# A change to a kernel

A Trainium2 kernel in Tile for eight cores. Each change is traced through the code before it is run; then its result is given, and at the end why.

## The inputs

From the reference program:

~~~python
D_MODEL = 1024
BATCH = 1
SEQ = 1024
DEPTH = 2
CHUNK = 64
Q_BLOCK = 128
HEAD_DIM = 64
NEG_INF = -1e30
LN_EPS = 1e-5
RMS_EPS = 1e-6
MLA_HEADS = 8
MLA_Q_RANK = 384
MLA_KV_RANK = 256
MLA_NOPE = 64
MLA_ROPE = 32
MLA_V = 64
ROPE_THETA = 10000.0
SWA_HEADS = 8
SWA_KV_HEADS = 2
SWA_WINDOW = 128
SWA_LEFT_CHUNKS = SWA_WINDOW // CHUNK
FOX_HEADS = 8
CK_HEADS = 8
CK_LEFT_CHUNKS = 8
REL_MAX = 256
REL_TABLE = REL_MAX + CHUNK
D_FF = -(-8 * D_MODEL // (3 * 256)) * 256
DEEPNORM_ALPHA = (2 * DEPTH) ** 0.25
DEEPNORM_BETA = (8 * DEPTH) ** -0.25
AB_SPLITS = (MLA_Q_RANK, MLA_KV_RANK, MLA_ROPE, SWA_HEADS * HEAD_DIM, SWA_KV_HEADS * HEAD_DIM, SWA_KV_HEADS * HEAD_DIM)
CD_SPLITS = (FOX_HEADS * HEAD_DIM,) * 3 + (FOX_HEADS,) + (CK_HEADS * HEAD_DIM,) * 3
AB_MIX = MLA_HEADS * MLA_V + SWA_HEADS * HEAD_DIM
CD_MIX = (FOX_HEADS + CK_HEADS) * HEAD_DIM
kernel_name = 'hybrid_chunk_causal_mla_swa_fox_relpos_deepnorm'
_drawn_inputs = setup_float32
def setup_float32(seed: int = 0) -> dict:
    key = jax.random.key(0)
    ks = jax.random.split(key, 20)
    ne, no = (DEPTH + 1) // 2, DEPTH // 2
    f32 = jnp.float32
    def normal(k, shape, scale):
        return jax.random.normal(k, shape, f32) * scale
    def gain(k, shape):
        return 1.0 + normal(k, shape, 0.02)
    return {
        'x': normal(ks[0], (BATCH, SEQ, D_MODEL), 1.0),
        'ab_w_in': normal(ks[1], (ne, D_MODEL, sum(AB_SPLITS)), D_MODEL ** -0.5),
        'ab_q_norm': gain(ks[2], (ne, MLA_Q_RANK)),
        'ab_w_uq': normal(ks[3], (ne, MLA_Q_RANK, MLA_HEADS * (MLA_NOPE + MLA_ROPE)), MLA_Q_RANK ** -0.5),
        'ab_kv_norm': gain(ks[4], (ne, MLA_KV_RANK)),
        'ab_w_ukv': normal(ks[5], (ne, MLA_KV_RANK, MLA_HEADS * (MLA_NOPE + MLA_V)), MLA_KV_RANK ** -0.5),
        'ab_sinks': normal(ks[6], (ne, SWA_HEADS), 0.5),
        'ab_w_out': normal(ks[7], (ne, AB_MIX, D_MODEL), DEEPNORM_BETA * AB_MIX ** -0.5),
        'cd_w_in': normal(ks[8], (no, D_MODEL, sum(CD_SPLITS)), D_MODEL ** -0.5),
        'cd_b_forget': jax.random.uniform(ks[9], (no, FOX_HEADS), dtype=f32, minval=1.0, maxval=5.0),
        'cd_rel_bias': normal(ks[10], (no, REL_TABLE, CK_HEADS), 0.2),
        'cd_w_out': normal(ks[11], (no, CD_MIX, D_MODEL), DEEPNORM_BETA * CD_MIX ** -0.5),
        'ln1_g': gain(ks[12], (DEPTH, D_MODEL)),
        'ln1_b': normal(ks[13], (DEPTH, D_MODEL), 0.02),
        'ffn_w_gate': normal(ks[14], (DEPTH, D_MODEL, D_FF), D_MODEL ** -0.5),
        'ffn_w_up': normal(ks[15], (DEPTH, D_MODEL, D_FF), D_MODEL ** -0.5),
        'ffn_w_down': normal(ks[16], (DEPTH, D_FF, D_MODEL), DEEPNORM_BETA * D_FF ** -0.5),
        'ln2_g': gain(ks[17], (DEPTH, D_MODEL)),
        'ln2_b': normal(ks[18], (DEPTH, D_MODEL), 0.02),
    }
def setup_float32(seed=0):
    import zlib
    import numpy as np
    out = dict(_drawn_inputs(seed))
    spreads = {}
    factors = {'ab_q_norm': 8.0, 'ab_kv_norm': 8.0, 'ab_sinks': 74.785, 'cd_rel_bias': 8.0}
    for name, (base, spread) in spreads.items():
        noise = np.random.default_rng([zlib.crc32(name.encode()), seed]).standard_normal(out[name].shape)
        drawn = base * np.exp(spread * noise) if base else spread * noise
        out[name] = jnp.asarray(drawn.astype(out[name].dtype))
    for name, factor in factors.items():
        out[name] = (out[name] * factor).astype(out[name].dtype)
    return out
def setup_inputs():
    return {k: jnp.asarray(v).astype(jnp.bfloat16) for k, v in setup_float32(0).items()}
~~~

## The kernel

This version passes the check below. Parts that the changes do not touch are left out, as marked.

~~~python
import numpy as np
import ml_dtypes
from concourse import bass, mybir
from concourse.masks import make_identity
from concourse.replica_groups import CoreAddress, get_dma_mask_from_physical, logical_to_physical_core_id
BF = mybir.dt.bfloat16
F32 = mybir.dt.float32
FH = mybir.dt.float16
ACT = mybir.ActivationFunctionType
ALU = mybir.AluOpType
AX = mybir.AxisListType
NEG = -1e30
ALPHA = float(4 ** 0.25)
ALL8 = ("core_a", "core_b", "hbm")
GROUPS = [list(range(8))]
def input_shard_spec():
    return {
        "x": (None, ALL8, None),
        "ab_sinks": (None, ALL8),
        "cd_b_forget": (None, ALL8),
        "cd_rel_bias": (None, None, ALL8),
    }
def _bf(a):
    return np.ascontiguousarray(np.asarray(a, np.float32).astype(ml_dtypes.bfloat16))
def _f32(a):
    return np.ascontiguousarray(np.asarray(a, np.float32))
# ... lines 27 to 51 left out
def kernel(tc, ins, outs):
# ... lines 53 to 59 left out
    cscr = nc.dram_tensor("c_scr", [1024], F32)
    fscr = nc.dram_tensor("rel_scr", [768], BF)
    pid = nc.sync.partition_id()
    from contextlib import ExitStack, nullcontext
    es = ExitStack()
    with es:
        cst = es.enter_context(tc.sbuf_pool(name="cst", bufs=1))
# ... lines 67 to 69 left out
        wk = es.enter_context(tc.sbuf_pool(name="wk", bufs=2))
        ps = es.enter_context(tc.psum_pool(name="ps", bufs=2))
        def psA():
            return ps.tile([128, 1024], F32, name="psA", tag="A")
        def psB():
            return ps.tile([128, 512], F32, name="psB", tag="B")
        def psC():
            return ps.tile([128, 512], F32, name="psC", tag="C")
        def psBb():
            return ps.tile([128, 8, 128], BF, name="psBb", tag="B")
        def psBh():
            return ps.tile([128, 8, 128], FH, name="psBh", tag="B")
        def psCh():
            return ps.tile([128, 8, 128], FH, name="psCh", tag="C")
        def warm(n, p=None):
            p = psA()[:, 0:512] if p is None else p
            for _ in range(n):
                tc.keep_in_program_order(nc.tensor.matmul(p, ident[:], wsrc[:], start=True, stop=True))
        def gate(inst, ev):
            tc.add_manual_dep(inst.ins, ev.ins.name, mybir.DependencyInfo(mybir.DependencyClass.Sync, mybir.DependencyReason.DATA), reason="load after send")
        def load(dst, src, ev=None):
            d = nc.sync.dma_start(out=dst, in_=src)
            if ev is not None:
                gate(d, ev)
            return d
        def load_wout(src, ev):
            t = wp.tile([128, 8, 1024], BF, name="wo", tag="wo")
            v = src.rearrange("(two r p) f -> two p r f", two=2, p=64)
            load(t[0:64], v[0], ev)
            return t, lambda e: load(t[64:128], v[1], e)
        def load_gu(layer, ev):
            t = wp.tile([128, 8, 512], BF, name="wgu", tag="wgu")
            for i, nm in enumerate(("ffn_w_gate", "ffn_w_up")):
                load(t[:, :, 256 * i:256 * i + 256], ins[nm][layer].rearrange("(k p) f -> p k f", p=128)[:, :, bass.ds(pid * 256, 256)], ev)
            return t
        def load_gul(layer, evs, t=None, h0=0, sel=(0, 1)):
            if t is None:
                t = wp.tile([128, 8, 1536], BF, name="wgul", tag="wgul")
            for h, ev in enumerate(evs, h0):
                for i in sel:
                    nm = ("ffn_w_gate", "ffn_w_up")[i]
                    c = 768 * h + 384 * i
                    load(t[:, :, c:c + 384], ins[nm][layer].rearrange("(k p) f -> p k f", p=128)[:, :, 2048 + 384 * h:2432 + 384 * h], ev)
            return t
        def load_wd(layer, i, ev):
            w = ins["ffn_w_down"][layer]
            if i == 2:
                t = wp.tile([128, 6, 1024], BF, name="wd2", tag="wd2")
                v = w[2048:2816].rearrange("(r p) d -> p r d", p=128)
            else:
                t = wp.tile([128, 8, 1024], BF, name=f"wd{i}", tag=f"wd{i}")
                v = w[0:2048].rearrange("(r i p) d -> i p r d", i=2, p=128)[i]
            for h in range(4 - i // 2):
                load(t[:, 2 * h:2 * h + 2], v[:, 2 * h:2 * h + 2], ev)
            return t
        x_own = act.tile([128, 1024], BF, name="x_own", tag="xo")
        nc.sync.dma_start(out=x_own[:], in_=ins["x"][0])
        ident = cst.tile([128, 128], BF, name="ident")
        make_identity(nc, ident[:])
        wsrc = cst.tile([128, 512], BF, name="wsrc")
        nc.vector.memset(wsrc[:], 0.5)
        identh = cst.tile([128, 128], FH, name="identh")
        make_identity(nc, identh[:])
        identf = cst.tile([128, 128], F32, name="identf")
        make_identity(nc, identf[:])
        win = ins["ab_w_in"][0].rearrange("(k p) f -> p k f", p=128)
        fa = wp.tile([128, 8192], BF, name="fa", tag="wd1")
        fb = wp.tile([128, 8192], BF, name="fb", tag="wd2")
        fc = wp.tile([128, 8192], BF, name="fc", tag="wd0")
        def part(t, off, kk, nn):
            return t[:, off:off + kk * nn].rearrange("p (k f) -> p k f", k=kk)
# ... lines 141 to 145 left out
        vrow = cst.tile([69, 128], BF, name="vrow")
        load(vrow[64:67, :], ins["ab_q_norm"][0].rearrange("(k p) -> k p", p=128))
        load(vrow[67:69, :], ins["ab_kv_norm"][0].rearrange("(k p) -> k p", p=128))
        for i, nm in enumerate(("ln1_g", "ln1_b", "ln2_g", "ln2_b")):
# ... lines 150 to 152 left out
        ropet = cst.tile([128, 64], F32, name="ropet")
# ... lines 154 to 156 left out
        swab = cst.tile([128, 256], BF, name="swab")
        load(swab[:], swa_d[bass.ds(pid, 1)].rearrange("o p f -> (o p) f"))
        sinkc = cst.tile([128, 1], BF, name="sinkc")
        load(sinkc[:], ins["ab_sinks"][0:1, 0:1].to_broadcast([128, 1]))
        bfc = cst.tile([128, 896], BF, name="bfc")
        mla_mask, fox_mask = bfc[:, 0:128], bfc[:, 128:256]
        ck_mask = bfc[:, 256:896]
        mone = cst.tile([128, 1], F32, name="mone")
        nc.gpsimd.memset(mone[:], -1.0)
        mhalf = cst.tile([128, 2], F32, name="mhalf")
        nc.vector.memset(mhalf[:], -0.5)
        onesb = cst.tile([128, 1], BF, name="onesb")
        nc.vector.memset(onesb[:], 1.0)
        def late_consts(ev):
            bfor = cst.tile([128, 1], BF, name="bfor")
            load(bfor[:], ins["cd_b_forget"][0:1, 0:1].to_broadcast([128, 1]), ev)
            f32c = cst.tile([128, 256], F32, name="f32c")
            load(f32c[:], f32c_d[:, :], ev)
            frow = cst.tile([1, 768], BF, name="frow")
            load(frow[:, 64:384], ins["cd_rel_bias"].rearrange("o t h -> o (t h)"), ev)
            nc.gpsimd.tensor_copy(frow[:, 0:64], frow[:, 64:65].to_broadcast([1, 64]))
            nc.gpsimd.tensor_copy(frow[:, 384:768], frow[:, 383:384].to_broadcast([1, 384]))
            return bfor, f32c[:, 0:128], f32c[:, 128:256], frow
        def chunk_bias(frow):
            load(fscr[:].rearrange("(o f) -> o f", o=1), frow[:])
            hank = cst.tile([128, 640], BF, name="hank")
            base = fscr[:]
            load(hank[:], bass.AP(base.tensor, base.offset, [[1, 128], [1, 640]]))
            ckb = cst.tile([128, 640], F32, name="ckb")
            nc.gpsimd.tensor_tensor(out=ckb[:], in0=ck_mask, in1=hank[:, ::-1], op=ALU.subtract)
            return ckb
        r_qks = rcv.tile([64, 8, 256], BF, name="r_qks")
        r_vs = rcv.tile([128, 8, 64], BF, name="r_vs")
        r_qkm = rcv.tile([96, 8, 256], FH, name="r_qkm")
        r_vm = rcv.tile([128, 8, 64], BF, name="r_vm")
        r_o1 = rcv.tile([128, 8, 128], BF, name="r_o1")
        r_o2 = rcv.tile([128, 8, 128], BF, name="r_o2")
        r_xall = rcv.tile([128, 8192], FH, name="r_xall")
        r_x = [[r_xall[:, 2048 * (2 * h + e):2048 * (2 * h + e + 1)].rearrange("p (r f) -> p r f", r=8) for e in range(2)] for h in range(2)]
        r_out = [r_xall[:, 4096 * h:4096 * h + 4096].bitcast(BF).rearrange("p (r f) -> p r f", r=8) for h in range(2)]
        r_h = [rcv.tile([w, 8, 128], BF, name=f"r_h{i}") for i, w in enumerate((128, 128))]
        shared = [r_qks, r_vs, r_qkm, r_vm, r_o1, r_o2] + r_h + [r_xall]
        cc = es.enter_context(tc.collective(replica_groups=GROUPS, shared_outs=[t[:] for t in shared], sems=27))
        sems = iter(cc.sems)
        def a2a(dst, src):
            sem = next(sems)
            inc = cc.remote_dma_broadcast_einops(dst[:], src, remote_sem=sem, rearrange="R P S F -> S P R F")
            cc.wait_inc(sem, inc, acquire=[dst[:]])
            return cc.last_trigger
        def allg(dst, src):
            sem = next(sems)
            inc = cc.remote_dma_broadcast_einops(dst[:], src, remote_sem=sem, repeat="R p f -> S p R f")
            cc.wait_inc(sem, inc, acquire=[dst[:]])
            return cc.last_trigger
        def lnvec(which, layer, k):
            i = {"ln1_g": 0, "ln1_b": 1, "ln2_g": 2, "ln2_b": 3}[which]
            c = 16 * i + 8 * layer + k
            return vt[:, c:c + 1]
        xT = act.tile([128, 8, 128], BF, name="xT", tag="xTa")
# ... lines 216 to 224 left out
        s_qks = act.tile([64, 8, 256], BF, name="s_qks", tag="t4")
        s_vs = act.tile([128, 8, 64], BF, name="s_vs")
# ... lines 227 to 243 left out
        wo = wp.tile([128, 8, 1024], BF, name="wo", tag="wo")
        wosrc = ins["ab_w_out"][0].rearrange("(two r p) f -> two p r f", two=2, p=64)
        pv = ps.tile([128, 8, 128], BF, name="pvt", tag="C")
        nc.tensor.transpose(pv[:, 0, 0:69], vrow[:, :], ident[0:69, 0:69])
        vt = cst.tile([128, 69], F32, name="vt")
# ... lines 249 to 258 left out
        cqT = act.tile([128, 3, 128], FH, name="cqT")
        ckvT = act.tile([128, 2, 128], FH, name="ckvT")
        sqq = act.tile([128, 5, 128], BF, name="sqq")
        krs = act.tile([128, 32], F32, name="krs")
# ... lines 263 to 272 left out
        var = act.tile([128, 2], F32, name="var")
        nc.vector.tensor_scalar(out=var[:, 0:1], in0=pss[:, 0:1], scalar1=96.0 / 384, scalar2=96e-6, op0=ALU.mult, op1=ALU.add)
        nc.vector.tensor_scalar(out=var[:, 1:2], in0=pss[:, 1:2], scalar1=1.0 / 256, scalar2=1e-6, op0=ALU.mult, op1=ALU.add)
        rs = act.tile([128, 2], F32, name="rs")
        nc.gpsimd.tensor_tensor(out=rs[:], in0=var[:], in1=mhalf[:], op=ALU.pow)
        rsq, rskv = rs[:, 0:1], rs[:, 1:2]
        rsv = act.tile([128, 1], F32, name="rsv")
        nc.vector.tensor_scalar(out=rsv[:], in0=rskv, scalar1=1.0 / ALPHA, scalar2=None, op0=ALU.mult)
        k_sb = act.tile([128, 8, 96], FH, name="k_sb", tag="kq")
        q_sb = act.tile([128, 8, 96], FH, name="q_sb", tag="kqb")
        kt1 = act.tile([128, 32], F32, name="kt1")
        kt2 = act.tile([128, 32], F32, name="kt2")
# ... lines 285 to 296 left out
        s_vm = act.tile([128, 8, 64], BF, name="s_vm")
        qr1 = act.tile([128, 8, 32], F32, name="qr1")
        qr2 = act.tile([128, 8, 32], F32, name="qr2")
# ... lines 300 to 311 left out
        s_qkm = act.tile([96, 8, 256], FH, name="s_qkm", tag="t4b")
# ... lines 313 to 323 left out
        wgu = load_gu(0, g1)
# ... lines 325 to 327 left out
        negsink = cst.tile([128, 1], F32, name="negsink")
        nc.gpsimd.tensor_scalar(out=negsink[:], in0=sinkc[:], scalar1=-1.0, scalar2=None, op0=ALU.mult)
        cdv = wp.tile([128, 8, 385], BF, name="cdv", tag="cd")
        cin = ins["cd_w_in"][0].rearrange("(k p) f -> p k f", p=128)
        Ls = [act.tile([128, 257], F32, name=f"Ls{i}", tag=("hl", "xT_ring")[i], bufs=(1, 2)[i]) for i in range(2)]
        for i in range(2):
            nc.gpsimd.tensor_scalar(out=Ls[i][:, 256:257], in0=sinkc[:], scalar1=-1.0, scalar2=None, op0=ALU.mult)
        def attend(tag, b, j0, lhsT, kT, V, o_dst, negbias=None, diag=None, init=None, sink=None):
            n = (b - j0 + 1) * 128
            nb = n // 128
            S = psA()
# ... lines 339 to 342 left out
            if tag == "s":
                tc.add_manual_dep(mm.ins, mla_last.ins.name, mybir.DependencyInfo(mybir.DependencyClass.NoSync, mybir.DependencyReason.DATA), reason="latent path first")
            if diag is not None:
                nc.tensor.matmul(S[:, n - 128:n], ident[:], diag, start=False, stop=True)
            nm = wk.tile([128, 1], F32, name="nm", tag="nm", bufs=4)
            l = wk.tile([128, 1], F32, name="l", tag="l", bufs=4)
            P = wk.tile([128, 1024], BF, name="P", tag="P", bufs=3)
# ... lines 350 to 352 left out
            else:
                if sink is None:
                    L = wk.tile([128, 1024], F32, name="L", tag="L", bufs=2)
# ... lines 356 to 358 left out
                nc.vector.tensor_tensor_reduce(out=L[:, L0:L0 + n], in0=negbias, in1=S[:, 0:n], scale=1.0, scalar=(init if init is not None else 3e38), op0=ALU.add, op1=ALU.min, accum_out=nm[:])
                nc.scalar.activation(P[:, 0:m], L[:, L0:L0 + m], ACT.Exp, bias=nm[:], scale=-1.0, accum_out=l[:])
            yield
            PTp = psBb()
            for j in range(nb):
                nc.tensor.transpose(PTp[:, j, :], P[:, 128 * j:128 * j + 128], ident[:])
            PT = wk.tile([128, 8, 128], BF, name="PT", tag="PT", bufs=3)
            nc.vector.tensor_copy(PT[:, 0:nb], PTp[:, 0:nb])
            ri = wk.tile([128, 1], F32, name="ri", tag="ri", bufs=4)
            if tag in "cf" and not (tag == "f" and b < 2):
                nc.gpsimd.tensor_tensor(out=ri[:], in0=l[:], in1=mone[:], op=ALU.pow)
            else:
                nc.vector.reciprocal(ri[:], l[:])
            yield
            O = psC()
            for j in range(nb):
                nc.tensor.matmul(O[:, 0:64], PT[:, j, :], V(j0 + j), start=(j == 0), stop=(j == nb - 1))
            nc.scalar.activation(o_dst, O[:, 0:64], ACT.Copy, scale=ri[:])
        def pipeline(gens, manual=True, t0=0):
            gens = list(gens)
            engines = {mybir.EngineType.PE, mybir.EngineType.Activation, mybir.EngineType.DVE}
            with tc.manual_schedule(engines=engines) if manual else nullcontext():
                for t in range(t0, len(gens) + 3):
                    for d in (0, 2, 3):
                        if 0 <= t - d < len(gens):
                            next(gens[t - d], None)
        o_sb = act.tile([128, 8, 128], BF, name="o_sb", tag="osb")
        swa_gens = []
        for b in range(8):
            j0 = max(0, b - 1)
            swa_gens.append(attend("s", b, j0, r_qks[:, b, 0:128], lambda j, m: r_qks[:, j:j + m, 128:256], lambda j: r_vs[:, j, :], o_sb[:, b, 64:128],
                   negbias=swab[:, 128 * (j0 - b + 1):256], init=negsink[:], sink=negsink[:]))
        mla_gens = []
        for b in range(7, -1, -1):
            mla_gens.append(attend("m", b, 0, r_qkm[:, b, 0:128], lambda j, m: r_qkm[:, j:j + m, 128:256], lambda j: r_vm[:, j, :], o_sb[:, b, 0:64], diag=mla_mask))
        pipeline(swa_gens + mla_gens)
        def send_o(o_t, dst, nm):
            so = act.tile([128, 8, 128], BF, name=nm, tag="xo")
            pot = [psBb(), ps.tile([128, 8, 128], BF, name="pot", tag="C")]
            for b in range(8):
                nc.tensor.transpose(pot[b % 2][:, b // 2, :], o_t[:, b, :], ident[:])
            sov = so[:].rearrange("p (b two) t -> p two b t", two=2)
            nc.vector.tensor_copy(sov[:, 0], pot[0][:, 0:4])
            nc.scalar.copy(sov[:, 1], pot[1][:, 0:4])
            warm(5)
            return a2a(dst, so[:])
        go = send_o(o_sb, r_o1, "so1")
        wgul = load_gul(0, (g1, go))
        wd2 = load_wd(0, 2, go)
        pairf = cst.tile([128, 128], F32, name="pairf")
        for h in range(2):
            nc.gpsimd.tensor_tensor(out=pairf[:, 64 * h:64 * h + 64], in0=identf[:, 0:64], in1=identf[:, 64:128], op=ALU.add)
        nc.gpsimd.tensor_scalar(out=pairf[:], in0=pairf[:], scalar1=0.5, scalar2=None, op0=ALU.mult)
        epsr = cst.tile([128, 2], F32, name="epsr")
        nc.gpsimd.memset(epsr[:, 0:1], 0.0)
        nc.gpsimd.memset(epsr[:, 1:2], 1e-5 / ALPHA ** 2)
        class Order:
            def __init__(self):
                self.t, self.steps = 0.0, []
            def flush(self):
                while self.steps and self.steps[0][0] <= self.t:
                    self.steps.pop(0)[1]()
            def unit(self, cost, fn, *a):
                self.flush()
                fn(*a)
                self.t += cost
            def norm(self, steps):
                t = self.t
                self.steps = sorted(self.steps + [(t + d, fn) for d, fn in steps], key=lambda v: v[0])
                return t
            def idle_to(self, t):
                while self.steps and self.steps[0][0] <= t:
                    self.steps.pop(0)[1]()
                self.t = max(self.t, t)
            def done(self):
                while self.steps:
                    self.steps.pop(0)[1]()
        order = Order()
        PE_ONLY = {mybir.EngineType.PE}
        T_PAIR, T_T0, T_T1, T_END = 0.9, 2.4, 2.7, 3.4
        def z_start(z, xc):
            for k in range(4):
                for f in range(2):
                    nc.tensor.matmul(z[64 * f:64 * f + 64, 128 * k:128 * k + 128], xc(f, k), ident[:], start=(k == 0), stop=False)
        def after(inst, prev):
            tc.add_manual_dep(inst.ins, prev.ins.name, mybir.DependencyInfo(mybir.DependencyClass.NoSync, mybir.DependencyReason.DATA), reason="first half first")
        def ln_stats(z, prev=None):
            st = wk.tile([128, 6], F32, name="st", tag="st")
            bs = nc.vector.bn_stats(out=st[:], in_=z)
            if prev is not None:
                after(bs, prev)
            mv = wk.tile([128, 2], F32, name="mv", tag="mv")
            nc.vector.bn_aggr(out=mv[:], in_=st[:])
            pps = []
            def eps():
                pps.append(psB()[:, 0:2])
                nc.tensor.matmul(pps[0], pairf[:], epsr[:], start=True, stop=False)
            def pair():
                pp = pps[0]
                nc.tensor.matmul(pp, pairf[:], mv[:], start=False, stop=True)
                dm = wk.tile([128, 1], F32, name="dm", tag="dm")
                nc.vector.tensor_tensor(out=dm[:], in0=mv[:, 0:1], in1=pp[:, 0:1], op=ALU.subtract)
                ve = wk.tile([128, 1], F32, name="ve", tag="ve")
                nc.vector.scalar_tensor_tensor(out=ve[:], in0=dm[:], scalar=dm[:], in1=pp[:, 1:2], op0=ALU.mult, op1=ALU.add)
                rstd = wk.tile([128, 1], F32, name="rstd", tag="rstd")
                nc.gpsimd.tensor_tensor(out=rstd[:], in0=ve[:], in1=mhalf[:, 0:1], op=ALU.pow)
                negm = wk.tile([128, 1], F32, name="negm", tag="mean")
                nc.vector.tensor_scalar(out=negm[:], in0=pp[:, 0:1], scalar1=-1.0, scalar2=None, op0=ALU.mult)
                return negm, rstd
            return eps, pair
        def ln_T(z, xt, hf, gname, bname, layer, evs, prev=None, last=None):
            eps, pair = ln_stats(z, prev)
            zc = [wk.tile([128, 256], FH, name=f"zc{hf}{e}", tag=f"zc{hf}{e}", bufs=1) for e in range(2)]
            D = wk.tile([128, 64], FH, name=f"D{hf}", tag=f"D{hf}", bufs=1)
            def norm():
                negm, rstd = pair()
                nc.vector.tensor_scalar(out=zc[0][:], in0=z[:, 0:256], scalar1=negm[:], scalar2=None, op0=ALU.add)
                nc.scalar.activation(zc[1][:], z[:, 256:512], ACT.Identity, bias=negm[:])
                nc.vector.tensor_scalar(out=D[:], in0=pairf[:, 0:64], scalar1=rstd[:], scalar2=2.0, op0=ALU.mult, op1=ALU.mult)
            def turn(e):
                p = [psB(), psC()]
                for k in range(2):
                    for f in range(2):
                        nc.tensor.matmul(p[f][:, 64 * k:64 * k + 64], zc[e][64 * f:64 * f + 64, 128 * k:128 * k + 128], D[64 * f:64 * f + 64, :], start=True, stop=True)
                for k in range(2):
                    kk = 2 * e + k
                    ev = nc.vector.tensor_scalar(out=xt[:, hf, 2 * kk, :], in0=p[0][:, 64 * k:64 * k + 64], scalar1=lnvec(gname, layer, kk), scalar2=lnvec(bname, layer, kk), op0=ALU.mult, op1=ALU.add)
                    nc.scalar.activation(xt[:, hf, 2 * kk + 1, :], p[1][:, 64 * k:64 * k + 64], ACT.Identity, bias=lnvec(bname, layer, 4 + kk), scale=lnvec(gname, layer, 4 + kk))
                evs.append(allg(r_x[hf][e], xt[:, hf, 4 * e:4 * e + 4, :].rearrange("p k f -> p (k f)")))
                if last is not None:
                    last.append(ev)
            return order.norm([(T_PAIR - 0.4, eps), (T_PAIR, norm), (T_T0, lambda: turn(0)), (T_T1, lambda: turn(1))])
        def new_xt(nm):
            return act.tile([128, 2, 8, 64], FH, name=nm, tag="xT_ring", bufs=2)
        def xcut(xt, hf):
            return lambda f, k: xt[:, hf, 2 * k + f, :]
        def out_proj_ln(xcs, r_o, w, gname, bname, layer, nm):
            xt = new_xt(nm)
            evs = []
            def mm(zh, hf, r):
                for f in range(2):
                    nc.tensor.matmul(zh[64 * f:64 * f + 64, :], r_o[:, r, 64 * hf:64 * hf + 64], w[:, r, 512 * f:512 * f + 512], start=False, stop=(r == 7))
            for hf in range(2):
                zh = psA()[:, 0:512]
                order.unit(0.27, z_start, zh, xcs(hf))
                for r in range(8):
                    order.unit(0.263, mm, zh, hf, r)
                if hf == 0:
                    last = []
                    tA = ln_T(zh, xt, hf, gname, bname, layer, evs, None, last)
            order.idle_to(tA + T_T1)
            order.idle_to(tA + T_END)
            ln_T(zh, xt, 1, gname, bname, layer, evs, last[-1])
            return xt, evs
        POS = [4 * (q % 2) + q // 2 for q in range(8)]
        def xk(hf, q):
            return r_x[hf][q // 4][:, :, 64 * (q % 4):64 * (q % 4) + 64]
        def xt8(hf, q, t):
            return r_x[hf][q // 4][:, t, 64 * (q % 4):64 * (q % 4) + 64]
        def ffn(xt, wgu, wgul, wdown, tail, mid=None):
            def act_mul(dst, n, g, u):
                th = wk.tile([128, 512], F32, name="th", tag="L", bufs=2)
                nc.scalar.activation(th[:, 0:n], g, ACT.Tanh, scale=0.5)
                gs = wk.tile([128, 512], F32, name="gs", tag="PT", bufs=3)
                nc.vector.scalar_tensor_tensor(out=gs[:, 0:n], in0=th[:, 0:n], scalar=1.0, in1=g, op0=ALU.add, op1=ALU.mult)
                v = lambda t: t.rearrange("p (a b) -> p a b", b=64)
                nc.vector.scalar_tensor_tensor(out=dst, in0=v(gs[:, 0:n]), scalar=0.5 / ALPHA, in1=v(u), op0=ALU.mult, op1=ALU.mult)
            sh = [act.tile([128, 8, 2, 64], BF, name=f"sh{i}", tag=("kq", "kqb")[i]) for i in range(2)]
            hl = act.tile([128, 2, 6, 64], BF, name="hl", tag="hl")
            def loc(p, hf, i, j):
                c = 768 * (j // 3) + 384 * i + 128 * (j % 3)
                for q in range(8):
                    nc.tensor.matmul(p[:, 512 * i + 64 * j:512 * i + 64 * j + 64], wgul[:, POS[q], c:c + 128], xt[:, hf, q, :], start=(q == 0), stop=(q == 7))
            for hf in range(2):
                p = psA()
                for i in range(2):
                    for j in range(6):
                        order.unit(0.264, loc, p, hf, i, j)
                act_mul(hl[:, hf], 384, p[:, 0:384], p[:, 512:896])
            order.done()
            wd = wdown()
            pgu = [[psB(), psC()], [psB(), psC()]]
            for q in range(8):
                for i in range(2):
                    for g in range(2):
                        c = 256 * g + 128 * i
                        nc.tensor.matmul(pgu[i][g][:], wgu[:, POS[q], c:c + 128], xk(0, q), start=(q == 0), stop=(q == 7))
            for i in range(2):
                act_mul(sh[0][:, :, i, :], 512, pgu[i][0][:], pgu[i][1][:])
            ga = a2a(r_h[0], sh[0][:].rearrange("p r i t -> p r (i t)"))
            if mid is not None:
                mid(ga)
            for i in range(2):
                p = psA()
                for g in range(2):
                    c = 256 * g + 128 * i
                    for q in range(8):
                        nc.tensor.matmul(p[:, 512 * g:512 * g + 512], wgu[:, POS[q], c:c + 128], xk(1, q), start=(q == 0), stop=(q == 7))
                act_mul(sh[1][:, :, i, :], 512, p[:, 0:512], p[:, 512:1024])
            if mid is not None:
                tc.keep_in_program_order(nc.scalar.preload_act_table_set("natural_log_exp_and_others"))
            gh = a2a(r_h[1], sh[1][:].rearrange("p r i t -> p r (i t)"))
            def down(zh, h, w, stop):
                for f in range(2):
                    nc.tensor.matmul(zh[64 * f:64 * f + 64, :], h, w[:, 512 * f:512 * f + 512], start=False, stop=stop)
            for hf in range(2):
                zh = psA()[:, 0:512]
                order.unit(0.27, z_start, zh, xcut(xt, hf))
                for j in range(6):
                    order.unit(0.263, down, zh, hl[:, hf, j, :], wd[2][:, j, :], False)
                for i in range(2):
                    for r in range(8):
                        order.unit(0.263, down, zh, r_h[hf][:, r, 64 * i:64 * i + 64], wd[i][:, r, :], i == 1 and r == 7)
                tail(hf, zh)
            return gh
        pe = tc.manual_schedule(engines=PE_ONLY)
        pe.__enter__()
        x1T, evs = out_proj_ln(lambda hf: (lambda f, k: xT[:, 4 * f + k, 64 * hf:64 * hf + 64]), r_o1, wo, "ln1_g", "ln1_b", 0, "x1T")
        def wdown1():
            g2 = evs[-1]
            wd = [load_wd(0, 0, g2), load_wd(0, 1, g2), wd2]
            return wd
        def qkv_load(ga):
            for i, off in enumerate((0, 1544, 512, 2056, 1024, 2568)):
                load(cdv[:, :, 64 * i:64 * i + 64], cin[:, :, bass.ds(pid * 64 + off, 64)], ga)
            load(cdv[:, :, 384:385], cin[:, :, bass.ds(pid + 1536, 1)], ga)
        x2T = new_xt("x2T")
        ev3 = []
        gh = ffn(x1T, wgu, wgul, wdown1, lambda hf, z: ln_T(z, x2T, hf, "ln2_g", "ln2_b", 0, ev3), qkv_load)
        wo, wo_rest = load_wout(ins["cd_w_out"][0], gh)
        order.idle_to(order.t + 0.3)
        pAf = []
        def qk_mm(hf, q):
            for i in range(2):
                nc.tensor.matmul(pAf[hf][i], cdv[:, POS[q], 128 * i:128 * i + 128], xk(hf, q), start=(q == 0), stop=(q == 7))
        p = psA()
        pAf.append((p[:, 0:512], p[:, 512:1024]))
        for q in range(8):
            order.unit(0.526, qk_mm, 0, q)
        order.done()
        g3 = ev3[-1]
        wo_rest(g3)
        wgu = load_gu(1, g3)
        wgul = wp.tile([128, 8, 1536], BF, name="wgul", tag="wgul")
        load_gul(1, (g3,), wgul, 0, (0,))
        pv3 = [psB(), psB(), psC()]
        pAf.append((psA()[:, 0:512], psA()[:, 0:512]))
        pe.__exit__(None, None, None)
        qF = act.tile([128, 1024], BF, name="qF", tag="kq")
        qC = act.tile([128, 1024], BF, name="qC")
        nc.gpsimd.memset(qF[64:128, :], 0.0)
        nc.gpsimd.memset(qC[0:64, :], 0.0)
        kT2 = act.tile([128, 1024], BF, name="kT2", tag="kqb")
        v2 = act.tile([128, 8, 128], BF, name="v2", tag="xTa")
        fz = act.tile([128, 8], F32, name="fz")
        def qk_evac(hf):
            def halfv(t):
                return t.rearrange("p (r h t) -> p h r t", h=2, t=64)[:, hf]
            def ps(t):
                return t.rearrange("p (r t) -> p r t", t=64)
            nc.vector.tensor_scalar(out=halfv(qC[64:128, :]), in0=ps(pAf[hf][0][64:128]), scalar1=-0.125, scalar2=None, op0=ALU.mult)
            nc.scalar.copy(halfv(kT2[:]), ps(pAf[hf][1]))
            nc.scalar.activation(halfv(qF[0:64, :]), ps(pAf[hf][0][0:64]), ACT.Copy, scale=-0.125)
        def v_evac(i):
            m = 3 if i < 2 else 2
            pvv = pv3[i][:, 0:129 * m].rearrange("p (t c) -> p t c", t=m)
            if i < 2:
                nc.vector.tensor_scalar(out=v2[:, 3 * i:3 * i + m, :], in0=pvv[:, :, 0:128], scalar1=1.0 / ALPHA, scalar2=None, op0=ALU.mult)
            else:
                nc.scalar.mul(v2[:, 3 * i:3 * i + m, :], pvv[:, :, 0:128], 1.0 / ALPHA)
        t_abs, t_e, t_l, lf, tot, zero8, inc8, ccol = (act.tile([128, 8], F32, name=nm) for nm in ("t_abs", "t_e", "t_l", "lf", "tot", "zero8", "inc8", "ccol"))
        crt = act.tile([8, 128], F32, name="crt")
        crow = act.tile([128, 1024], F32, name="crow", tag="t4")
        o2_sb = act.tile([128, 8, 128], BF, name="o2_sb", tag="osb")
        nc.gpsimd.memset(zero8[:], 0.0)
        engines = {mybir.EngineType.PE, mybir.EngineType.Activation, mybir.EngineType.DVE}
        gcs = []
        def c_row():
            nc.vector.tensor_copy(crt[:], pct[0:8, 0:128])
            nc.sync.dma_start(out=cscr[:].rearrange("(t p) -> t p", p=128), in_=crt[:])
            gcs.append(nc.sync.dma_start(out=crow[:], in_=cscr[:].rearrange("(o f) -> o f", o=1).to_broadcast([128, 1024])))
        ck_gens, fox_gens = [], []
        for b in range(8):
            j0 = max(0, b - 4)
            ck_gens.append(attend("c", b, j0, qC[:, 128 * b:128 * b + 128], lambda j, m: kT2[:, 128 * j:128 * (j + m)], lambda j: v2[:, j, 64:128], o2_sb[:, b, 64:128],
                   negbias=ckb[:, 128 * (j0 - b + 4):640]))
        for b in range(8):
            n = 128 * (b + 1)
            fox_gens.append(attend("f", b, 0, qF[:, 128 * b:128 * b + 128], lambda j, m: kT2[:, 128 * j:128 * (j + m)], lambda j: v2[:, j, 0:64], o2_sb[:, b, 0:64],
                   negbias=crow[:, 0:n], diag=fox_mask))
        with tc.manual_schedule(engines=engines):
            qk_evac(0)
            for q in range(8):
                for t in range(8):
                    for hf in range(2):
                        nc.tensor.matmul(pv3[t // 3][64 * hf:64 * hf + 64, 129 * (t % 3):129 * (t % 3) + 129], xt8(hf, q, t), cdv[:, POS[q], 256:385], start=(q == 0 and t % 3 == 0), stop=(q == 7 and (t % 3 == 2 or t == 7)))
            for i in range(3):
                m = 3 if i < 2 else 2
                pvv = pv3[i][:, 0:129 * m].rearrange("p (t c) -> p t c", t=m)
                nc.vector.tensor_scalar(out=fz[:, 3 * i:3 * i + m], in0=pvv[:, :, 128], scalar1=bfor[:], scalar2=None, op0=ALU.add)
            nc.vector.scalar_tensor_tensor(out=t_abs[:], in0=fz[:], scalar=-1.0, in1=fz[:], op0=ALU.mult, op1=ALU.max)
            nc.scalar.activation(t_e[:], t_abs[:], ACT.Exp, scale=-1.0)
# ... lines 661 to 665 left out
            pcs = psC()
            nc.tensor.matmul(pcs[:, 0:8], tri, lf[:], start=True, stop=True)
            nc.tensor.matmul(pcs[:, 8:16], onesf, lf[:], start=True, stop=True)
            v_evac(0)
            nc.vector.tensor_copy(tot[:], pcs[:, 8:16])
            nc.vector.tensor_tensor_scan(out=inc8[:], data0=tot[:], data1=zero8[:], initial=0.0, op0=ALU.add, op1=ALU.add)
            nc.vector.tensor_sub(out=inc8[:], in0=inc8[:], in1=tot[:])
            nc.vector.tensor_tensor(out=ccol[:], in0=pcs[:, 0:8], in1=inc8[:], op=ALU.add)
            for q in range(4, 7):
                qk_mm(1, q)
# ... lines 676 to 680 left out
            v_evac(1)
            pipeline(ck_gens + fox_gens[::-1], False)
        gc = gcs[0]
        load_gul(1, (gc,), wgul, 0, (1,))
        load_gul(1, (gc,), wgul, 1)
        wd2 = load_wd(1, 2, gc)
        go2 = send_o(o2_sb, r_o2, "so2")
        wd = [load_wd(1, 0, go2)]
        pe = tc.manual_schedule(engines=PE_ONLY)
        pe.__enter__()
        x3T, ev4 = out_proj_ln(lambda hf: xcut(x2T, hf), r_o2, wo, "ln1_g", "ln1_b", 1, "x3T")
        lng = cst.tile([128, 512], BF, name="lng")
        lnb = cst.tile([128, 512], BF, name="lnb")
        def wdown2():
            g4 = ev4[-1]
            wd.extend([load_wd(1, 1, g4), wd2])
            for t, nm in ((lng, "ln2_g"), (lnb, "ln2_b")):
                for f in range(2):
                    load(t[64 * f:64 * f + 64, :], ins[nm][1:2, 512 * f:512 * f + 512].to_broadcast([64, 512]), g4)
            return wd
        yo = act.tile([128, 2, 512], BF, name="yo", tag="xo")
        ov = out[0].rearrange("(r h t) (f j) -> h f t r j", h=2, t=64, f=2)
        parts = (((1, 4, 0, 512), (4, 8, 0, 512)), ((1, 8, 0, 256), (1, 8, 256, 512)))
        def phys(logical, node):
            return logical_to_physical_core_id(logical, node)
        def send_out(hf):
            fin = [next(sems) for _ in parts[hf]]
            for arm in tc.SwitchCoreId(engines=[mybir.EngineType.Pool], n=128):
                rank, node = arm.logical % 8, arm.node_id_4
                base_core = arm.logical - rank
                if rank == 0:
                    for f, (a, b, c, d) in zip(fin, parts[hf]):
                        total = sum(bin(get_dma_mask_from_physical(phys(base_core + r, node), arm.pa.phys)).count("1") for r in range(a, b))
                        cc.wait_inc(f, total, acquire=[r_out[hf][:, a:b, c:d]])
                else:
                    dst = phys(base_core, node)
                    ca = CoreAddress.from_physical(dst)
                    mask = get_dma_mask_from_physical(arm.pa.phys, dst)
                    for f, (a, b, c, d) in zip(fin, parts[hf]):
                        if a <= rank < b:
                            cc.remote_dma(r_out[hf][:, rank, c:d], yo[:, hf, c:d], remote_sem=f, pid=ca.pnc, routing_id=ca.rid, dma_engine_mask=mask)
            for f in range(2):
                (nc.sync, nc.scalar)[f].dma_start(out=ov[hf, f][:, 0, :], in_=yo[64 * f:64 * f + 64, hf, :])
            for a, b, c, d in parts[hf]:
                for f in range(2):
                    (nc.sync, nc.scalar)[f].dma_start(out=ov[hf, f][:, a:b, c:d], in_=r_out[hf][64 * f:64 * f + 64, a:b, c:d])
        def finish(hf, z):
            if hf == 1:
                order.done()
                pe.__exit__(None, None, None)
                send_out(0)
            eps, pair = ln_stats(z)
            def norm():
                negm, rstd = pair()
                yt = wk.tile([128, 512], F32, name="yt", tag="PT", bufs=3)
                for c in (slice(0, 256), slice(256, 512)):
                    nc.vector.scalar_tensor_tensor(out=yt[:, c], in0=z[:, c], scalar=negm[:], in1=lng[:, c], op0=ALU.add, op1=ALU.mult)
                    nc.vector.scalar_tensor_tensor(out=yo[:, hf, c], in0=yt[:, c], scalar=rstd[:], in1=lnb[:, c], op0=ALU.mult, op1=ALU.add)
            if hf == 0:
                return order.norm([(T_PAIR - 0.4, eps), (T_PAIR, norm)])
            eps()
            norm()
            send_out(1)
        ffn(x3T, wgu, wgul, wdown2, finish)
~~~

## The check

Each version is built for the chip and then run in the instruction-level simulator with its race detector on. The run must end, and the outputs must be finite and agree with the reference within bounds. A version can fail by a data race, a semaphore race, a deadlock, NaN or inf, wrong values, a read of memory that it has not written, or a refusal by the build. The simulator fills memory that was never written with NaN and refuses most reads of bytes that still belong to an earlier tile. Tile gives a tile its slot at its first write; tiles of one tag take their slots in the order in which the code first writes them, while other ready work may be reordered; a deadlock over slots is found when the kernel is built.

## Change 1, to the kernel above

~~~diff
--- before.py
+++ after.py
@@ -409,6 +409,11 @@
         for h in range(2):
             nc.gpsimd.tensor_tensor(out=pairf[:, 64 * h:64 * h + 64], in0=identf[:, 0:64], in1=identf[:, 64:128], op=ALU.add)
         nc.gpsimd.tensor_scalar(out=pairf[:], in0=pairf[:], scalar1=0.5, scalar2=None, op0=ALU.mult)
+        quadf = cst.tile([128, 128], F32, name="quadf")
+        nc.gpsimd.tensor_tensor(out=quadf[:, 0:32], in0=pairf[:, 0:32], in1=pairf[:, 32:64], op=ALU.add)
+        nc.gpsimd.tensor_scalar(out=quadf[:, 0:32], in0=quadf[:, 0:32], scalar1=0.5, scalar2=None, op0=ALU.mult)
+        for h in range(1, 4):
+            nc.gpsimd.tensor_copy(quadf[:, 32 * h:32 * h + 32], quadf[:, 0:32])
         epsr = cst.tile([128, 2], F32, name="epsr")
         nc.gpsimd.memset(epsr[:, 0:1], 0.0)
         nc.gpsimd.memset(epsr[:, 1:2], 1e-5 / ALPHA ** 2)
@@ -466,6 +471,27 @@
                 nc.vector.tensor_scalar(out=negm[:], in0=pp[:, 0:1], scalar1=-1.0, scalar2=None, op0=ALU.mult)
                 return negm, rstd
             return eps, pair
+        def ln_stats4(z):
+            st = wk.tile([128, 6], F32, name="st", tag="st")
+            nc.vector.bn_stats(out=st[:], in_=z)
+            mv = wk.tile([128, 2], F32, name="mv", tag="mv")
+            nc.vector.bn_aggr(out=mv[:], in_=st[:])
+            nc.vector.scalar_tensor_tensor(out=mv[:, 1:2], in0=mv[:, 0:1], scalar=mv[:, 0:1], in1=mv[:, 1:2], op0=ALU.mult, op1=ALU.add)
+            pps = []
+            def eps():
+                pps.append(psB()[:, 0:2])
+                nc.tensor.matmul(pps[0], quadf[:], epsr[:], start=True, stop=False)
+            def pair():
+                pp = pps[0]
+                nc.tensor.matmul(pp, quadf[:], mv[:], start=False, stop=True)
+                negm = wk.tile([128, 1], F32, name="negm", tag="mean")
+                nc.vector.tensor_scalar(out=negm[:], in0=pp[:, 0:1], scalar1=-1.0, scalar2=None, op0=ALU.mult)
+                ve = wk.tile([128, 1], F32, name="ve", tag="ve")
+                nc.vector.scalar_tensor_tensor(out=ve[:], in0=negm[:], scalar=pp[:, 0:1], in1=pp[:, 1:2], op0=ALU.mult, op1=ALU.add)
+                rstd = wk.tile([128, 1], F32, name="rstd", tag="rstd")
+                nc.gpsimd.tensor_tensor(out=rstd[:], in0=ve[:], in1=mhalf[:, 0:1], op=ALU.pow)
+                return negm, rstd
+            return eps, pair
         def ln_T(z, xt, hf, gname, bname, layer, evs, prev=None, last=None):
             eps, pair = ln_stats(z, prev)
             zc = [wk.tile([128, 256], FH, name=f"zc{hf}{e}", tag=f"zc{hf}{e}", bufs=1) for e in range(2)]
@@ -515,7 +541,7 @@
             return r_x[hf][q // 4][:, :, 64 * (q % 4):64 * (q % 4) + 64]
         def xt8(hf, q, t):
             return r_x[hf][q // 4][:, t, 64 * (q % 4):64 * (q % 4) + 64]
-        def ffn(xt, wgu, wgul, wdown, tail, mid=None):
+        def ffn(xt, wgu, wgul, wdown, tail, mid=None, tail4=None):
             def act_mul(dst, n, g, u):
                 th = wk.tile([128, 512], F32, name="th", tag="L", bufs=2)
                 nc.scalar.activation(th[:, 0:n], g, ACT.Tanh, scale=0.5)
@@ -561,7 +587,7 @@
             def down(zh, h, w, stop):
                 for f in range(2):
                     nc.tensor.matmul(zh[64 * f:64 * f + 64, :], h, w[:, 512 * f:512 * f + 512], start=False, stop=stop)
-            for hf in range(2):
+            for hf in range(2 if tail4 is None else 1):
                 zh = psA()[:, 0:512]
                 order.unit(0.27, z_start, zh, xcut(xt, hf))
                 for j in range(6):
@@ -570,6 +596,26 @@
                     for r in range(8):
                         order.unit(0.263, down, zh, r_h[hf][:, r, 64 * i:64 * i + 64], wd[i][:, r, :], i == 1 and r == 7)
                 tail(hf, zh)
+            if tail4 is None:
+                return gh
+            def start4(z, tk):
+                for k in range(2):
+                    for f in range(4):
+                        c = 2 * f + k
+                        nc.tensor.matmul(z[32 * f:32 * f + 32, 128 * k:128 * k + 128], xt[:, 1, 2 * (c % 4) + c // 4, tk], ident[:], start=(k == 0), stop=False, tile_position=(0, 32 * f))
+            def down4(z, h, w, stop):
+                for f in range(4):
+                    nc.tensor.matmul(z[32 * f:32 * f + 32, :], h, w[:, 256 * f:256 * f + 256], start=False, stop=stop, tile_position=(0, 32 * f))
+            for p in range(2):
+                z = psA()[:, 0:256]
+                tk = slice(32 * p, 32 * p + 32)
+                order.unit(0.14, start4, z, tk)
+                for j in range(6):
+                    order.unit(0.132, down4, z, hl[:, 1, j, tk], wd[2][:, j, :], False)
+                for i in range(2):
+                    for r in range(8):
+                        order.unit(0.132, down4, z, r_h[1][:, r, 64 * i + 32 * p:64 * i + 32 * p + 32], wd[i][:, r, :], i == 1 and r == 7)
+                tail4(p, z)
             return gh
         pe = tc.manual_schedule(engines=PE_ONLY)
         pe.__enter__()
@@ -691,54 +737,82 @@
         x3T, ev4 = out_proj_ln(lambda hf: xcut(x2T, hf), r_o2, wo, "ln1_g", "ln1_b", 1, "x3T")
         lng = cst.tile([128, 512], BF, name="lng")
         lnb = cst.tile([128, 512], BF, name="lnb")
+        lng4 = cst.tile([128, 256], BF, name="lng4")
+        lnb4 = cst.tile([128, 256], BF, name="lnb4")
         def wdown2():
             g4 = ev4[-1]
             wd.extend([load_wd(1, 1, g4), wd2])
             for t, nm in ((lng, "ln2_g"), (lnb, "ln2_b")):
                 for f in range(2):
                     load(t[64 * f:64 * f + 64, :], ins[nm][1:2, 512 * f:512 * f + 512].to_broadcast([64, 512]), g4)
+            for t, nm in ((lng4, "ln2_g"), (lnb4, "ln2_b")):
+                for f in range(4):
+                    load(t[32 * f:32 * f + 32, :], ins[nm][1:2, 256 * f:256 * f + 256].to_broadcast([32, 256]), g4)
             return wd
-        yo = act.tile([128, 2, 512], BF, name="yo", tag="xo")
-        ov = out[0].rearrange("(r h t) (f j) -> h f t r j", h=2, t=64, f=2)
-        parts = (((1, 4, 0, 512), (4, 8, 0, 512)), ((1, 8, 0, 256), (1, 8, 256, 512)))
+        yo = act.tile([128, 1024], BF, name="yo", tag="xo")
+        pieces = []
+        for c, n in ((0, 512), (512, 256), (768, 256)):
+            recv = r_xall[:, 8 * c:8 * c + 8 * n].bitcast(BF).rearrange("p (r f) -> p r f", r=8)
+            pieces.append((yo[:, c:c + n], recv, ((1, 4), (4, 8)) if n == 512 else ((1, 8),)))
+        o64 = out[0].rearrange("(r h t) (f j) -> h f t r j", h=2, t=64, f=2)
+        o32 = out[0].rearrange("(r h t) (f j) -> h f t r j", h=4, t=32, f=4)
         def phys(logical, node):
             return logical_to_physical_core_id(logical, node)
-        def send_out(hf):
-            fin = [next(sems) for _ in parts[hf]]
+        def send_out(i):
+            y, recv, groups = pieces[i]
+            fin = [next(sems) for _ in groups]
             for arm in tc.SwitchCoreId(engines=[mybir.EngineType.Pool], n=128):
                 rank, node = arm.logical % 8, arm.node_id_4
                 base_core = arm.logical - rank
                 if rank == 0:
-                    for f, (a, b, c, d) in zip(fin, parts[hf]):
+                    for f, (a, b) in zip(fin, groups):
                         total = sum(bin(get_dma_mask_from_physical(phys(base_core + r, node), arm.pa.phys)).count("1") for r in range(a, b))
-                        cc.wait_inc(f, total, acquire=[r_out[hf][:, a:b, c:d]])
+                        cc.wait_inc(f, total, acquire=[recv[:, a:b, :]])
                 else:
                     dst = phys(base_core, node)
                     ca = CoreAddress.from_physical(dst)
                     mask = get_dma_mask_from_physical(arm.pa.phys, dst)
-                    for f, (a, b, c, d) in zip(fin, parts[hf]):
+                    for f, (a, b) in zip(fin, groups):
                         if a <= rank < b:
-                            cc.remote_dma(r_out[hf][:, rank, c:d], yo[:, hf, c:d], remote_sem=f, pid=ca.pnc, routing_id=ca.rid, dma_engine_mask=mask)
-            for f in range(2):
-                (nc.sync, nc.scalar)[f].dma_start(out=ov[hf, f][:, 0, :], in_=yo[64 * f:64 * f + 64, hf, :])
-            for a, b, c, d in parts[hf]:
+                            cc.remote_dma(recv[:, rank, :], y, remote_sem=f, pid=ca.pnc, routing_id=ca.rid, dma_engine_mask=mask)
+            def store(a, b):
                 for f in range(2):
-                    (nc.sync, nc.scalar)[f].dma_start(out=ov[hf, f][:, a:b, c:d], in_=r_out[hf][64 * f:64 * f + 64, a:b, c:d])
+                    eng = (nc.sync, nc.scalar)[f]
+                    src = y.unsqueeze(1) if a == 0 else recv[:, a:b, :]
+                    if i == 0:
+                        eng.dma_start(out=o64[0, f][:, a:b, :], in_=src[64 * f:64 * f + 64])
+                    else:
+                        for g in (2 * f, 2 * f + 1):
+                            eng.dma_start(out=o32[1 + i, g][:, a:b, :], in_=src[32 * g:32 * g + 32])
+            store(0, 1)
+            for a, b in groups:
+                store(a, b)
         def finish(hf, z):
-            if hf == 1:
-                order.done()
-                pe.__exit__(None, None, None)
-                send_out(0)
             eps, pair = ln_stats(z)
             def norm():
                 negm, rstd = pair()
                 yt = wk.tile([128, 512], F32, name="yt", tag="PT", bufs=3)
-                for c in (slice(0, 256), slice(256, 512)):
-                    nc.vector.scalar_tensor_tensor(out=yt[:, c], in0=z[:, c], scalar=negm[:], in1=lng[:, c], op0=ALU.add, op1=ALU.mult)
-                    nc.vector.scalar_tensor_tensor(out=yo[:, hf, c], in0=yt[:, c], scalar=rstd[:], in1=lnb[:, c], op0=ALU.mult, op1=ALU.add)
-            if hf == 0:
+                nc.vector.scalar_tensor_tensor(out=yt[:], in0=z, scalar=negm[:], in1=lng[:], op0=ALU.add, op1=ALU.mult)
+                nc.vector.scalar_tensor_tensor(out=pieces[0][0], in0=yt[:], scalar=rstd[:], in1=lnb[:], op0=ALU.mult, op1=ALU.add)
+            return order.norm([(T_PAIR - 0.4, eps), (T_PAIR, norm)])
+        regions = [pe]
+        def finish4(p, z):
+            if p == 1:
+                order.done()
+            regions[-1].__exit__(None, None, None)
+            send_out(p)
+            if p == 0:
+                regions.append(tc.manual_schedule(engines=PE_ONLY))
+                regions[-1].__enter__()
+            eps, pair = ln_stats4(z)
+            def norm():
+                negm, rstd = pair()
+                yt = wk.tile([128, 512], F32, name="yt", tag="PT", bufs=3)
+                nc.vector.scalar_tensor_tensor(out=yt[:, 0:256], in0=z, scalar=negm[:], in1=lng4[:], op0=ALU.add, op1=ALU.mult)
+                nc.vector.scalar_tensor_tensor(out=pieces[1 + p][0], in0=yt[:, 0:256], scalar=rstd[:], in1=lnb4[:], op0=ALU.mult, op1=ALU.add)
+            if p == 0:
                 return order.norm([(T_PAIR - 0.4, eps), (T_PAIR, norm)])
             eps()
             norm()
-            send_out(1)
-        ffn(x3T, wgu, wgul, wdown2, finish)
+            send_out(2)
+        ffn(x3T, wgu, wgul, wdown2, finish, None, finish4)
~~~

### Trace

1. The diff, hunk by hunk.
 - `quadf` is a new F32 [128,128] in `cst`, built on Pool from `pairf`.
 - `ln_stats4` uses tags `st`, `mv`, `mean`, `ve`, `rstd` and one `psB`.
 - `ffn` gains `tail4`. With it the `hf` loop runs once, then two passes of 32 tokens write `psA()[:, 0:256]` in four column strips.
 - `lng4`, `lnb4` are new BF [128,256] with eight loads.
 - `yo` becomes [128,1024]. `pieces` cuts `yo` and `r_xall` at columns 0, 512, 768 (times 8 in `r_xall`).
 - `send_out` is called three times. `finish` serves only half 0, and `finish4` serves the two quarters and reopens the PE region.

2. Is `quadf` the right averaging matrix? `pairf[p,c]` is 0.5 where p and c agree modulo 64. `pairf[:, 0:32] + pairf[:, 32:64]` is 0.5 where p and c agree modulo 32, and 0.5 times that is 0.25. Copies at h=1,2,3 fill columns 32 to 127, so all 128 columns are written before `eps` reads them. Every Pool op works inside its own partitions. Each output column sums four partitions at 0.25, so `epsr` gives 1e-5/ALPHA², as before.

3. Are the statistics right? `bn_aggr` leaves mean and variance over 256 columns. The next line makes `mv[:,1:2]` mean² + var in place, one element per partition. The matmul gives `pp[0]` = overall mean and `pp[1]` = E[x²]+eps. `ve` is `negm*pp0 + pp1` = E[x²] − mean² + eps. That is the variance plus eps, and the four parts have equal size, so no weights are needed.
 Can VectorE take `scalar=pp[:,0:1]` together with `in1=pp[:,1:2]`, both in PSUM? The Trainium skill's PSUM page allows at most one tensor input from PSUM and says pointer scalars do not count. Here `in0=negm[:]` is in SBUF and the only PSUM tensor is `in1`, so the instruction is legal.

4. Features in `start4`. `xcut` gives half f, block k at index `2*k+f`, that is feature block 4f+k. `start4` has c = 2f+k and index `2 * (c % 4) + c // 4`. For f=0,k=0: c=0, index 0. For f=1,k=1: c=3, index 6. For f=3,k=1: c=7, index 7, which is block 3 of half 1. All agree, and z row 32f+t, column 128k+j is feature 256f+128k+j. `down4` uses `w[:, 256 * f:256 * f + 256]`, the same features.

5. Accumulation bits. `z` is in the first bank of the `psA` tile. At k=0 each f starts with `start=True` on quadrant f alone. The PSUM page says that clears the whole bank's bits in just that quadrant. At k=1, columns 128 to 255 have clear bits and are overwritten. Then 6+16 `down4` steps add over 256 columns in quadrants 0 to 3, with stop at i=1, r=7. One strip's start cannot wipe another's sum, since f names a distinct quadrant.
 Are the concurrent strips a bank conflict? All have row position 0 and K=128. The PSUM page says different column tiles may use one bank at once, and only different row tiles collide. `tile_position=(0, 32 * f)` agrees with an output start at 32f, which the TensorE page requires. M is 32, N is 128 or 256, within a bank. How the builder derives the tile size is not printed. Nothing here contradicts it.

6. Token slices. `hl[:, 1, j, tk]` is [128,32]. `r_h[1][:, r, 64*i+32*p : +32]` runs from column 0 (i=0,p=0) to 96..127 (i=1,p=1). That is inside 128 and matches the packing `r (i t)` of `sh[1]`.

7. Slots of tag A, bufs 2. In the order written: local half 0, local half 1, shared i=0, shared i=1, zh, z0, z1. z1 takes zh's slot. Are zh's readers traced before z1's first write? `finish(0)` queues steps at T+0.5 and T+0.9. Pass p=0 costs 0.14 + 22×0.132 = 3.04, so `flush` issues `eps` and `norm` during it, and both precede z1 in the PE order. z0 takes the slot of shared i=1, which `act_mul` has read. No circular wait appears.
 Each `eps` takes a fresh `psB`. In between only one `pair` matmul targets it, so the second and third statistics get their slots normally.

8. Is `yo[:, 0:512]` written before `send_out(0)` reads it? By step 7 the norm was traced in pass p=0, ahead of `finish4(0)`. For p=1, the queued steps of quarter 0 have likewise been flushed by 3.04, and `order.done()` covers the rest, so `yo[:, 512:768]` precedes `send_out(1)`. `send_out(2)` follows a direct `eps()`, `norm()`.
 The regions: `regions[0]` is the second `pe`, which is open. It is exited before the first `SwitchCoreId`. A second region is entered, and `regions[-1]` at p=1 exits that one. Each is entered and exited once.

9. Semaphores. Four early `a2a`, two for o1 and o2, four in the two `ffn`, eight `allg` in two `out_proj_ln`, four in the first layer's tails: 22 if the left-out lines hold one for each of the four early buffers. The old `parts` took 2+2, the new `groups` take 2+1+1. The total is unchanged against `sems=27`.
 Each `fin` has one waiting total over r in range(a,b) and the same ranks send, via `if a <= rank < b`. No semaphore is shared by two pieces.

10. Can remote writes hit `r_xall` while rank 0 still reads it? Piece 0 covers columns 0:4096, which is `r_x[0]`. A sender's piece 0 needs z of half 0, which needs `r_h[0]` from rank 0, which needs rank 0's `sh[0]`, computed after all `xk(0, q)` matmuls. Pieces 1 and 2 cover 4096:6144 and 6144:8192, which is `r_x[1]`. Both need `r_h[1]` from rank 0, hence all of its `xk(1, q)` matmuls for i=0 and 1. Arrival chains close both. Piece 1 and piece 2 bytes are disjoint, so an early piece 2 cannot touch what the stores of piece 1 read.

11. Pool blocks on rank 0 in the arm of `send_out(0)`, now before quarter 0's `pow`. Can that become a cycle? The other ranks' piece 0 rests on `r_h[0]` and on nothing rank 0 issues later. Other ranks only send in their arms. So the wait is met, and `pow` follows. The same holds for `send_out(1)`: its senders need `r_h[1]`, whose trigger `gh` is written earlier.

12. The stores. `o64[0, f][:, a:b, :]` is [64, b−a, 512] and its source is the same shape; `y.unsqueeze(1)[64f:64f+64]` is [64,1,512]. `o32` with h=4, t=32 puts quarter i at `o32[1 + i, g]`: i=1 gives tokens 64..95, i=2 gives 96..127. g covers 0 to 3 over the two queues. Ranks 0, then 1..7, cover every output row once. Rows (0,1), (1,4), (4,8) do so for piece 0.

13. Constants and space. `lng4` and `lnb4` get four [32,256] loads each, covering 128 partitions with features 256f to match step 4, and their readers come under the same names. Growth is 512+512+512 bytes per partition. The total cannot be formed. `yo` keeps 2048 bytes in tag `xo`, `yt` keeps its tag size.

14. Weighing. No fault was found. The riskiest new access is the four-strip accumulation in one bank, closed by `start=(k == 0)` on separate quadrants. Next is the earlier overwrite of `r_xall`, closed by the dependence through `r_h`. What stays open is the builder's treatment of `tile_position` and a PE region opened after a core switch. The forecast is a pass.

Verdict before the run: it passes the check (chance of passing: 80 in 100).

### Result

The version passed the check.

## Why change 1 passed

A near version was refused by the build:

~~~text
ValueError: I-2940: both tensor inputs of this Vector instruction are in PSUM, and the engine takes the second as zeros. Copy one of them to SBUF first
I-2940 was traced at kernel.py:578
~~~

From that version to this one:

~~~diff
--- before.py
+++ after.py
@@ -488,5 +488,5 @@
                 nc.vector.tensor_scalar(out=negm[:], in0=pp[:, 0:1], scalar1=-1.0, scalar2=None, op0=ALU.mult)
                 ve = wk.tile([128, 1], F32, name="ve", tag="ve")
-                nc.vector.scalar_tensor_tensor(out=ve[:], in0=pp[:, 0:1], scalar=negm[:], in1=pp[:, 1:2], op0=ALU.mult, op1=ALU.add)
+                nc.vector.scalar_tensor_tensor(out=ve[:], in0=negm[:], scalar=pp[:, 0:1], in1=pp[:, 1:2], op0=ALU.mult, op1=ALU.add)
                 rstd = wk.tile([128, 1], F32, name="rstd", tag="rstd")
                 nc.gpsimd.tensor_tensor(out=rstd[:], in0=ve[:], in1=mhalf[:, 0:1], op=ALU.pow)
~~~

The easiest break was the variance line in `ln_stats4`, which needs both columns of one PSUM result. The passing version writes `in0=negm[:], scalar=pp[:, 0:1], in1=pp[:, 1:2]`. `negm` lies in SBUF and `in1` is the only tensor input from PSUM. `pp[:, 0:1]` enters as the pointer scalar, which the Trainium skill's PSUM page says does not count against the limit of one PSUM tensor input on VectorE.

The near version differs only here: `in0=pp[:, 0:1], scalar=negm[:]`. The product is the same, but `in0` and `in1` are then both in PSUM. The build refused it with I-2940: both tensor inputs are in PSUM and the engine takes the second as zeros. Message and skill page state the same rule. The message names no operands, but only this line differs, and `in0` and `in1` are its two tensor inputs.

On the page's account, `in1` would read as zeros, leaving `ve` as minus the squared mean, without E[x²] or epsilon. That was not run.

The older `ln_stats` was protected by `dm`, an SBUF tile used as `in0` and as `scalar`, with `pp[:, 1:2]` the only PSUM tensor. The swap keeps the arithmetic: `negm*pp0 + pp1` is E[x²] + epsilon − mean².

On a chip. No chip run of this version is shown, and a pass in the simulator leaves that open.

The trace in hindsight. The forecast was right. Step 3 decided it: it found one PSUM tensor input in the variance line and set the other PSUM operand apart as a pointer scalar. Step 11 is false: "Pool blocks on rank 0 in the arm of `send_out(0)`". As called here, `cc.wait_inc` executes nothing and holds no engine; later accesses of the `acquire` buffers wait, here the stores that read `recv`. Its feared cycle through `pow` therefore had no basis. Step 9's count of 22 rested partly on left-out lines; with the four output semaphores it makes 26 of 27. The pass settles, for the build and simulator, the doubts about `tile_position` and the reopened PE region.

To carry over. When a new VectorE formula reads two columns of one PSUM result, check that at most one is a tensor input, and that any other enters as a pointer scalar or from SBUF, even if the operands commute.
